# A change to a kernel

A Trainium2 kernel in Tile for eight cores. Each change is traced through the code before it is run; then its result is given, and at the end why.

## The inputs

From the reference program:

~~~python
D_MODEL = 1024
BATCH = 1
SEQ = 1024
DEPTH = 2
A_HEADS = 8
A_HEAD_DIM = 64
A_WIDTH = A_HEADS * A_HEAD_DIM
IDX_HEADS = 8
IDX_DIM = 64
TOPK_MAX = 256
Q_BLOCK = 128
REL_BUCKETS = 32
REL_MAX_DIST = 128
B_HEADS = 4
B_KEY_DIM = 64
B_VAL_DIM = 128
B_KEY_WIDTH = B_HEADS * B_KEY_DIM
B_VAL_WIDTH = B_HEADS * B_VAL_DIM
GATE_RANK = 16
GATE_NORMALIZER = 16.0
GLA_CHUNK = 64
LRU_WIDTH = D_MODEL
LRU_BLOCKS = 4
LRU_BLOCK_DIM = LRU_WIDTH // LRU_BLOCKS
CONV_WIDTH = 4
LRU_C = 8.0
EPS = 1e-6
N_EVEN = (DEPTH + 1) // 2
N_ODD = DEPTH // 2
EVEN_SPLIT_SIZES = (
    A_WIDTH, A_WIDTH, A_WIDTH, A_WIDTH,
    IDX_HEADS * IDX_DIM, IDX_DIM, IDX_HEADS,
    B_KEY_WIDTH, B_KEY_WIDTH, B_VAL_WIDTH,
    B_VAL_WIDTH, GATE_RANK,
)
EVEN_IN = sum(EVEN_SPLIT_SIZES)
MIX_WIDTH_EVEN = A_WIDTH + B_VAL_WIDTH
kernel_name = "hybrid_dsa_gla_rglru_sandwich"
_drawn_inputs = setup_float32
def setup_float32(seed: int = 0) -> dict:
    key = jax.random.key(0)
    ks = jax.random.split(key, 20)
    f32 = jnp.float32
    def nrm(k, shape, scale):
        return jax.random.normal(k, shape, f32) * scale
    u = jax.random.uniform(ks[16], (N_ODD, LRU_WIDTH), f32, 0.9, 0.999)
    a0 = u ** (1.0 / LRU_C)
    return {
        'x': nrm(ks[0], (BATCH, SEQ, D_MODEL), 1.0),
        'rel_bias': nrm(ks[1], (REL_BUCKETS, A_HEADS), 0.2),
        'pre_norm': 1.0 + nrm(ks[2], (DEPTH, D_MODEL), 0.05),
        'post_norm': 1.0 + nrm(ks[3], (DEPTH, D_MODEL), 0.05),
        'even_w_in': nrm(ks[4], (N_EVEN, D_MODEL, EVEN_IN), D_MODEL ** -0.5),
        'even_gate_w2': nrm(ks[5], (N_EVEN, GATE_RANK, B_KEY_WIDTH), GATE_RANK ** -0.5),
        'even_gate_b2': nrm(ks[6], (N_EVEN, B_KEY_WIDTH), 0.1),
        'even_w_out': nrm(ks[7], (N_EVEN, MIX_WIDTH_EVEN, D_MODEL), MIX_WIDTH_EVEN ** -0.5),
        'odd_w_in': nrm(ks[8], (N_ODD, D_MODEL, 2 * LRU_WIDTH), D_MODEL ** -0.5),
        'odd_conv_w': nrm(ks[9], (N_ODD, CONV_WIDTH, LRU_WIDTH), CONV_WIDTH ** -0.5),
        'odd_conv_b': nrm(ks[10], (N_ODD, LRU_WIDTH), 0.02),
        'odd_w_a': nrm(ks[11], (N_ODD, LRU_BLOCKS, LRU_BLOCK_DIM, LRU_BLOCK_DIM), LRU_BLOCK_DIM ** -0.5),
        'odd_b_a': nrm(ks[12], (N_ODD, LRU_WIDTH), 0.02),
        'odd_w_x': nrm(ks[13], (N_ODD, LRU_BLOCKS, LRU_BLOCK_DIM, LRU_BLOCK_DIM), LRU_BLOCK_DIM ** -0.5),
        'odd_b_x': nrm(ks[14], (N_ODD, LRU_WIDTH), 0.02),
        'odd_lambda': jnp.log(a0) - jnp.log1p(-a0),
        'odd_w_out': nrm(ks[15], (N_ODD, LRU_WIDTH, D_MODEL), LRU_WIDTH ** -0.5),
    }
def setup_float32(seed=0):
    import zlib
    import numpy as np
    out = dict(_drawn_inputs(seed))
    spreads = {}
    factors = {'rel_bias': 3.087, 'odd_b_a': 22.387, 'odd_b_x': 8.0}
    for name, (base, spread) in spreads.items():
        noise = np.random.default_rng([zlib.crc32(name.encode()), seed]).standard_normal(out[name].shape)
        drawn = base * np.exp(spread * noise) if base else spread * noise
        out[name] = __import__('jax').numpy.asarray(drawn.astype(out[name].dtype))
    for name, factor in factors.items():
        out[name] = (out[name] * factor).astype(out[name].dtype)
    return out
def setup_inputs():
    return {k: jnp.asarray(v).astype(jnp.bfloat16) for k, v in setup_float32(0).items()}
~~~

## The kernel

This version passes the check below. Parts that the changes do not touch are left out, as marked.

~~~python
import contextlib
import math
import numpy as np
import ml_dtypes
import concourse.bass as bass
from concourse import mybir
dt = mybir.dt
A = mybir.AluOpType
F = mybir.ActivationFunctionType
X = mybir.AxisListType.X
BF, FP = dt.bfloat16, dt.float32
GROUPS = [list(range(8))]
NEG = -1.0e30
TOPK = 256.0
N_BISECT = 11
BIGNEG = -1.0e25
def input_shard_spec():
    return {"x": (None, ("core_a", "core_b", "hbm"), None)}
def _bucket(n):
    n = np.maximum(n, 0)
    nf = np.maximum(n, 1).astype(np.float32)
    large = 16 + (np.log(nf / np.float32(16)) / np.float32(math.log(8.0)) * np.float32(16)).astype(np.int32)
    return np.where(n < 16, n, np.minimum(large, 31))
def _consts():
    bf = ml_dtypes.bfloat16
    p = np.arange(128)
    j = np.arange(2048)
    cmask = np.where(j[None, :] - 1024 <= p[:, None], 0.0, BIGNEG).astype(bf)
    ident = np.eye(128, dtype=np.float32).astype(bf)
    jj = np.arange(384)
    d = jj - 127
# ... lines 32 to 37 left out
    pm = (np.arange(8)[None, :] < np.arange(8)[:, None]).astype(np.float32)
    return cmask, ident, oneh.astype(bf), pm
def kernel(tc, ins, outs):
    nc = tc.nc
# ... lines 42 to 49 left out
    pid_dve = nc.vector.partition_id()
    x_d = ins["x"]
    w_in = ins["even_w_in"]
    ET = mybir.EngineType
    es = contextlib.ExitStack()
    with es:
        P = es.enter_context(tc.sbuf_pool(name="main", bufs=1))
        W2 = es.enter_context(tc.sbuf_pool(name="work", bufs=2))
        PS = es.enter_context(tc.psum_pool(name="ps", bufs=1))
        DR = es.enter_context(tc.tile_pool(name="dr", bufs=1, space=bass.MemoryType.DRAM))
        es.enter_context(tc.manual_schedule(engines={ET.SP, ET.PE, ET.Activation, ET.DVE}))
        stage = [None]
        def T(shape, dtype, name, **k):
            return P.tile(shape, dtype, name=name, **k)
        def L(shape, dtype, name, **k):
            return stage[0].tile(shape, dtype, name=name, **k)
        es0 = contextlib.ExitStack()
        stage[0] = es0.enter_context(tc.sbuf_pool(name="layer0", bufs=1))
        def big(name):
            return PS.tile([128, 1024], FP, name=name, tag="big", bufs=2)
        def sm(name, shape=(128, 512), dtype=FP):
            return PS.tile(list(shape), dtype, name=name, tag="sm", bufs=4)
        def after(load, inst):
            tc.add_manual_dep(load.ins, inst.ins.name,
                              mybir.DependencyInfo(mybir.DependencyClass.Sync, mybir.DependencyReason.DATA), reason="load order")
        def behind(inst, first):
            tc.add_manual_dep(inst.ins, first.ins.name,
                              mybir.DependencyInfo(mybir.DependencyClass.NoSync, mybir.DependencyReason.DATA), reason="issue order")
        def load(dst, src):
            return nc.sync.dma_start(out=dst, in_=src)
        def load2(dst, src):
            return nc.scalar.dma_start(out=dst, in_=src)
        def wsl(lo, hi):
            return w_in[0, :, lo:hi].rearrange("(k p) f -> p k f", p=128)
        x = T([128, 1024], BF, "x")
        load(x[:], x_d[0, :, :])
        ident = T([128, 128], BF, "ident")
        load(ident[:], ident_d[:, :])
        prm = T([56, 128], BF, "prm")
        load2(prm[0:16, :], ins["pre_norm"][:, :].rearrange("l (k p) -> (l k) p", p=128))
        w_ik = L([128, 8, 72], BF, "w_ik")
        load(w_ik[:], wsl(2560, 2632))
        w_lr = L([128, 8, 16], BF, "w_lr")
        load(w_lr[:], wsl(4168, 4184))
        w2 = L([17, 256], BF, "w2")
        load2(w2[0:16, :], ins["even_gate_w2"][0, :, :])
        load2(w2[16:17, :], ins["even_gate_b2"][0:1, :])
        relb = L([32, 8], BF, "relb")
        load2(relb[:], ins["rel_bias"][:, :])
        oneh = L([32, 384], BF, "oneh")
        load2(oneh[:], oneh_d[:, :])
        load2(prm[16:24, :], ins["odd_lambda"][0, :].rearrange("(k p) -> k p", p=128))
        load2(prm[24:56, :], ins["odd_conv_w"][0].rearrange("j (k p) -> (j k) p", p=128))
        WQ = T([128, 8, 1024], BF, "WQ", tag="WQ")
        load(WQ[:, :, 512:1024], wsl(2048, 2560))
        pm = T([128, 8], FP, "pm")
        load(pm[:], pm_d[bass.ds(pid_sp, 1), :].partition_broadcast(128))
        cmask = L([128, 1024], BF, "cmask", tag="cm")
# ... lines 108 to 122 left out
        nc.vector.memset(wt[:], 0.0)
        def warm(n, size=128, when=None):
            pw = sm("pw")
            for i in range(n):
                mm = nc.tensor.matmul(pw[:, 0:size], lhsT=wt[:, 0:128], rhs=wt[:, 0:size], start=True, stop=True)
                if i == 0 and when is not None:
                    after(mm, when)
        ident32 = T([128, 128], FP, "ident32")
        nc.gpsimd.tensor_copy(ident32[:], ident[:])
        ones32 = T([128, 128], FP, "ones32")
        nc.gpsimd.memset(ones32[:], 1.0)
# ... lines 134 to 140 left out
        def rstd_of(ss, n, name):
            v = T([128, ss.shape[1]], FP, name + "v")
            r = T([128, ss.shape[1]], FP, name + "r")
            nc.gpsimd.tensor_scalar(out=v[:], in0=ss[:], scalar1=1.0 / n, scalar2=1e-6, op0=A.mult, op1=A.add)
            last_pow[0] = nc.gpsimd.tensor_tensor(out=r[:], in0=v[:], in1=mhalf[:].to_broadcast(list(ss.shape)), op=A.pow)
            return r
        def rstd2(src, name, scale=1.0):
            sa = T([128, 2], FP, name + "s")
            nc.scalar.activation(junk[:, 0:512], src[:, 0:512], F.Square, scale=scale / 32.0, accum_out=sa[:, 0:1])
            nc.vector.tensor_tensor_reduce(out=junk[:, 512:1024], in0=src[:, 512:1024], in1=src[:, 512:1024], scale=scale * scale / 1024.0, scalar=0.0,
                                           op0=A.mult, op1=A.add, accum_out=sa[:, 1:2])
            v = T([128, 1], FP, name + "v")
            rr = T([128, 1], FP, name + "r")
            nc.gpsimd.tensor_scalar(out=v[:], in0=sa[:, 0:1], scalar1=sa[:, 1:2], scalar2=1e-6, op0=A.add, op1=A.add)
            last_pow[0] = nc.gpsimd.tensor_tensor(out=rr[:], in0=v[:], in1=mhalf[:], op=A.pow)
            return rr
        def transposed(src, wcol, name, act=True):
            dst = T([128, 8, 128], BF, name, tag=name)
            for hf in range(2):
                pt = sm("pt" + name, (128, 4, 128), BF)
                for q in range(4):
                    k = hf * 4 + q
                    nc.tensor.transpose(pt[:, q, :], src[:, k * 128:(k + 1) * 128], ident[:])
                if hf == 0 or not act:
                    sl = slice(hf * 4, hf * 4 + 4)
                    nc.vector.tensor_tensor(out=dst[:, sl, :], in0=pt[:], in1=wcol[:, sl].unsqueeze(2).to_broadcast([128, 4, 128]), op=A.mult)
                else:
                    for q in range(4):
                        nc.scalar.activation(dst[:, 4 + q, :], pt[:, q, :], F.Copy, scale=wcol[:, 4 + q:5 + q])
            return dst
        streams = iter(range(100))
        def allgather(dst, src):
            with tc.high_priority(), tc.collective(replica_groups=GROUPS, shared_outs=[dst], sems=1, stream=next(streams)) as cc:
                (r,) = cc.sems
                inc = cc.remote_dma_broadcast_einops(dst, src, remote_sem=r, repeat="R p f -> S p R f")
                cc.wait_inc(r, inc, acquire=[dst])
        r0 = rstd2(x, "r0")
        pow0 = last_pow[0]
# ... lines 179 to 263 left out
        WK = T([128, 8, 1024], BF, "WK", tag="WK")
        ld_k = load(WK[:, :, 0:512], wsl(512, 1024))
        after(ld_k, ev_graw)
        Ge = DR.tile([8, 384], BF, name="Ge")
        load(Ge[:], Gexp[:])
        Gd = DR.tile([8, 384], BF, name="Gd")
# ... lines 270 to 279 left out
        def acc(h, hf):
            nc.tensor.matmul(psc[hf][:, 0:512], lhsT=dg[:, h, :], rhs=rls[hf, h][:], start=(h == 0), stop=(h == 7))
        def mask(hf):
            nc.tensor.matmul(psc[hf][:, 0:512], lhsT=ident[:], rhs=cmask[:, hf * 512:(hf + 1) * 512], start=False, stop=True, skip_group_check=True)
        amax2 = T([128, 2], FP, "amax2")
        def accs(u):
            hf, h2 = u
            acc(2 * h2, hf)
            acc(2 * h2 + 1, hf)
            if h2 == 3:
                nc.vector.tensor_reduce(out=amax2[:, hf:hf + 1], in_=psc[hf][:, 0:512], axis=X, op=A.max, apply_absolute_value=True)
            if h2 == 3 and hf == 0:
                nc.vector.tensor_scalar(out=amax2[:, 0:1], in0=amax2[:, 0:1], scalar1=1e-12, scalar2=None, op0=A.max)
        units = [(hf, h2) for hf in range(2) for h2 in range(4)]
        for n, (hf, h2) in enumerate(units):
            for par in range(2):
# ... lines 296 to 298 left out
                rl = W2.tile([128, 512], BF, name="rl", tag="rl", bufs=4)
# ... lines 300 to 316 left out
        def k_chunk(c):
            for k in range(8):
                nc.tensor.matmul(pk[:, c, :], lhsT=WK[:, k, c * 128:(c + 1) * 128], rhs=xnT[:, k, :], start=(k == 0), stop=(k == 7))
# ... lines 320 to 326 left out
        for hf in range(2):
            nc.scalar.activation(s32[:, hf * 512:(hf + 1) * 512], psc[hf][:, 0:512], F.Copy, scale=rn[:], bias=0.5)
        KG = L([128, 8, 512], BF, "KG")
# ... lines 330 to 388 left out
        nc.tensor.matmul(pGc[:, 0, :], lhsT=usb[:, 0:128], rhs=sp[:], start=True, stop=True)
        nc.tensor.matmul(pGc[:, 1, :], lhsT=usb[:, 128:256], rhs=sp[:], start=True, stop=True)
        eq = L([128, 256], FP, "eq")
        ek = L([128, 256], FP, "ek")
        et = L([128, 256], FP, "et")
        nc.scalar.activation(et[:], pGc[:, 1, :], F.Exp)
        nc.scalar.activation(eq[:], pGc[:, 0, :], F.Exp)
        ev_ek = nc.scalar.activation(ek[:], pGc[:, 0, :], F.Exp, scale=-1.0)
        pgt = sm("pgt", (128, 2, 2))
        for p2 in range(2):
            nc.tensor.matmul(pgt[:, p2, :], lhsT=sp[:, p2 * 128:(p2 + 1) * 128], rhs=usb[:, 256:258], start=True, stop=True)
        U_own = L([128, 130], FP, "U_own")
        nc.scalar.copy(U_own[:, 128:130], pgt[:, :, 0])
# ... lines 402 to 404 left out
        def q_chunk(c):
            for k in range(8):
                nc.tensor.matmul(pq[:, c, :], lhsT=WQ[:, k, c * 128:(c + 1) * 128], rhs=xnT[:, k, :], start=(k == 0), stop=(k == 7))
# ... lines 408 to 410 left out
        q_chunk(3)
        qT = L([128, 4, 128], BF, "qT")
        ev_qT = nc.scalar.copy(qT[:], pq[:])
        pv = sm("pv", (128, 8, 64))
        for k in range(8):
            nc.tensor.matmul(pv[:], lhsT=xnT[:, k, :], rhs=WK[:, k, 512:1024], start=(k == 0), stop=(k == 7))
        nc.scalar.copy(v1v[:, :, 0:64], pv[:])
        VG = L([128, 8, 520], BF, "VG")
# ... lines 419 to 425 left out
        E = [L([128, 9, 4, 128], BF, "Ea"), L([128, 9, 4, 128], BF, "Eb")]
        for one in E:
            behind(nc.gpsimd.memset(one[:, 0], 0.0), pow0)
        def e_block(j):
            pl = big("pl")
            for par in range(2):
                for h2 in range(4):
                    b0 = par * 64
                    nc.tensor.matmul(pl[:, par * 512 + h2 * 128:par * 512 + (h2 + 1) * 128], lhsT=KG[b0:b0 + 64, j, h2 * 128:(h2 + 1) * 128],
                                     rhs=qT[b0:b0 + 64, h2, :], start=True, stop=True)
            for par in range(2):
                ev = nc.scalar.activation(E[par][:, 1 + j].rearrange("p a b -> p (a b)"), pl[:, par * 512:(par + 1) * 512], F.Exp, scale=0.125)
            return ev
        ev_e0 = e_block(0)
        w_ag = L([128, 8, 512], BF, "w_ag")
# ... lines 441 to 449 left out
        kt_ = nc.gpsimd.tensor_tensor(out=kt[:], in0=qk[:, 256:512], in1=et[:], op=A.mult)
        qd = L([128, 256], BF, "qd")
        kd = L([128, 256], BF, "kd")
        bis9 = bisect(1, kt_)
        qd_ = nc.gpsimd.tensor_tensor(out=qd[:], in0=qk[:, 0:256], in1=eq[:], op=A.mult)
        behind(qd_, bis9)
        bis10 = bisect(1, qd_)
        behind(nc.gpsimd.tensor_tensor(out=kd[:], in0=qk[:, 256:512], in1=ek[:], op=A.mult), bis10)
        sel = select()
        e_block(2)
        e_block(3)
        pbv = sm("pbv")
        for k in range(8):
            nc.tensor.matmul(pbv[:], lhsT=xnT[:, k, :], rhs=w_b[:, k, 512:1024], start=(k == 0), stop=(k == 7))
        bv = L([128, 512], BF, "bv")
        nc.scalar.copy(bv[:], pbv[:])
        e_block(4)
        e_block(5)
        pqd = sm("pqd", (128, 4, 128), BF)
        for c in range(2):
            nc.tensor.transpose(pqd[:, c, :], qd[:, c * 128:(c + 1) * 128], ident[:])
            nc.tensor.transpose(pqd[:, 2 + c, :], kd[:, c * 128:(c + 1) * 128], ident[:])
        pU = sm("pU", (128, 2, 128))
        for h in range(4):
            r0_ = (h % 2) * 64
            nc.tensor.matmul(pU[r0_:r0_ + 64, h // 2, :], lhsT=kt[:, h * 64:(h + 1) * 64], rhs=bv[:, h * 128:(h + 1) * 128],
                             start=True, stop=True)
        nc.scalar.copy(U_own[:, 0:128].bitcast(BF), pU[:].rearrange("p a b -> p (a b)"))
        UG = L([128, 8, 130], FP, "UG")
        allgather(UG[:], U_own[:])
        ev_e6 = e_block(6)
        e_block(7)
        band = E[1][:, bass.ds(pid_pool, 2)]
        nc.gpsimd.tensor_tensor(out=band, in0=band, in1=Tb[:, :, 1::2, ::-1], op=A.mult)
        band = E[0][:, bass.ds(pid_dve, 2)]
        nc.vector.tensor_tensor(out=band, in0=band, in1=Tb[:, :, 0::2, ::-1], op=A.mult)
        w_bg = L([128, 8, 512], BF, "w_bg")
        ld_bg = load(w_bg[:], wsl(3656, 4168))
        after(ld_bg, ev_e6)
        w_o = L([128, 8, 1024], BF, "w_o", tag="WB")
        wo_src = ins["even_w_out"][0].rearrange("(k p) f -> p k f", p=128)
        load(w_o[:, 0:4], wo_src[:, 0:4])
        load(w_o[:, 4:8], wo_src[:, 4:8])
        np0 = T([128, 1024], BF, "npost0")
        load(np0[:], ins["post_norm"][0:1, :].partition_broadcast(128))
        w_xr = T([128, 8, 1024], BF, "w_xr", tag="WQ")
        def odd_half(dst, hf, lo_):
            load(dst[:, :, hf * 512:(hf + 1) * 512], ins["odd_w_in"][0, :, lo_ + hf * 512:lo_ + (hf + 1) * 512].rearrange("(k p) f -> p k f", p=128))
        for hf in range(2):
            odd_half(w_xr, hf, 0)
        w_g = T([128, 8, 1024], BF, "w_g", tag="WK")
        for hf in range(2):
            odd_half(w_g, hf, 1024)
        def gate_mm(wt, name):
            pg = sm("pg" + name)
            for k in range(8):
                nc.tensor.matmul(pg[:], lhsT=xnT[:, k, :], rhs=wt[:, k, :], start=(k == 0), stop=(k == 7))
            return pg
        def gate_act(pg, name):
            th = L([128, 512], BF, "th" + name)
            nc.scalar.activation(th[:], pg[:], F.Tanh, scale=0.5)
            return th
        def gate_mul(pg, th, name):
            s = L([128, 512], FP, "sg" + name)
            nc.vector.scalar_tensor_tensor(out=s[:], in0=th[:], scalar=1.0, in1=pg[:], op0=A.add, op1=A.mult)
            return s
        warm(16)
        selT = L([128, 8, 128], BF, "selT", tag="dg")
        for hf in range(2):
            pselT = sm("pselT", (128, 4, 128), BF)
            for c in range(4):
                nc.tensor.transpose(pselT[:, c, :], sel[:, (hf * 4 + c) * 128:(hf * 4 + c + 1) * 128], ident[:])
            if hf == 0:
                nc.scalar.copy(selT[:, 0:4], pselT[:])
            else:
                nc.vector.tensor_copy(selT[:, 4:8], pselT[:])
        warm(3)
        pga = gate_mm(w_ag, "a")
        mixin = L([128, 1024], BF, "mixin")
        pavs = [sm("pav0", (128, 4, 65)), sm("pav1", (128, 4, 65))]
        rsum = T([128, 8], FP, "rsum")
        def gated(h):
            nc.vector.scalar_tensor_tensor(out=mixin[:, h * 64:(h + 1) * 64], in0=pavs[h % 2][:, h // 2, 0:64], scalar=rsum[:, h:h + 1],
                                           in1=sag[:, h * 64:(h + 1) * 64], op0=A.mult, op1=A.mult)
        def attend(h):
            par, h2 = h % 2, h // 2
            Pt = W2.tile([128, 8, 128], BF, name="Pt", tag="Pt", bufs=3)
            nc.vector.tensor_tensor(out=Pt[:], in0=E[par][:, 1:9, h2, :], in1=selT[:], op=A.mult)
            for c in range(8):
                nc.tensor.matmul(pavs[par][:, h2, :], lhsT=Pt[:, c, :], rhs=VG[:, c, h * 65:(h + 1) * 65],
                                 start=(c == 0), stop=(c == 7))
        okc = T([128, 2], FP, "okc")
        def in_range(par):
            o1 = T([128, 4], FP, f"o1{par}")
            o2 = T([128, 4], FP, f"o2{par}")
            nc.vector.tensor_scalar(out=o1[:], in0=pavs[par][:, :, 64], scalar1=1e-15, scalar2=None, op0=A.is_ge)
            nc.vector.tensor_scalar(out=o2[:], in0=pavs[par][:, :, 64], scalar1=1e30, scalar2=None, op0=A.is_le)
            nc.vector.tensor_tensor_reduce(out=o2[:], in0=o1[:], in1=o2[:], scale=1.0, scalar=0.0, op0=A.mult, op1=A.add, accum_out=okc[:, par:par + 1])
        attend(0)
        gm = T([128, 2, 8], FP, "gm")
# ... lines 550 to 556 left out
        for p2 in range(2):
            nc.scalar.activation(wE[:, p2, :], cum[:, p2, :], F.Exp, scale=-1.0, bias=tot[:, p2:p2 + 1])
        qkT = L([128, 4, 128], BF, "qkT")
        nc.scalar.copy(qkT[:], pqd[:])
        AT0 = L([128, 4, 128], BF, "AT0")
        for par in range(2):
            pA = sm("pA", (128, 2, 128))
            b0 = par * 64
            for g in range(2):
                nc.tensor.matmul(pA[:, g, :], lhsT=qkT[b0:b0 + 64, 2 + g, :], rhs=qkT[b0:b0 + 64, g, :], start=True, stop=True)
            nc.scalar.copy(AT0[:, par::2, :], pA[:])
        AT = L([128, 4, 128], BF, "AT")
# ... lines 569 to 573 left out
        US = L([128, 7, 2, 128], BF, "US")
        nc.gpsimd.tensor_tensor(out=US[:, 0:4], in0=UG[:, 0:4, 0:128].bitcast(BF).rearrange("p j (a v) -> p j a v", a=2),
                                in1=wS[:, 0:4].unsqueeze(3).to_broadcast([128, 4, 2, 128]), op=A.mult)
        for j in range(4, 7):
            for p2 in range(2):
                nc.scalar.activation(US[:, j, p2, :], UG[:, j, p2 * 64:(p2 + 1) * 64].bitcast(BF), F.Copy, scale=wS[:, j, p2:p2 + 1])
        for h in (4, 6):
            attend(h)
# ... lines 582 to 587 left out
        for j in range(7):
            nc.tensor.matmul(pS[:], lhsT=ident[:], rhs=US[:, j], start=(j == 0), stop=(j == 6))
        Sb = L([128, 4, 128], BF, "Sb")
        behind(nc.gpsimd.memset(Sb[:], 0.0), pow0)
# ... lines 592 to 594 left out
        attend(7)
        po = [sm("po0", (128, 2, 128)), sm("po1", (128, 2, 128))]
        for h in range(4):
            nc.tensor.matmul(po[h // 2][:, h % 2, :], lhsT=AT[:, h, :], rhs=bv[:, h * 128:(h + 1) * 128], start=True, stop=False)
            nc.tensor.matmul(po[h // 2][:, h % 2, :], lhsT=qkT[:, h // 2, :], rhs=Sb[:, h, :], start=False, stop=True)
        nc.vector.reciprocal(rsum[:, 0::2], pavs[0][:, :, 64])
        sbg = gate_mul(pgb, thb, "b")
        for h in (0, 2, 4, 6):
            gated(h)
# ... lines 604 to 609 left out
        for h in range(4):
            nc.scalar.activation(junk[:, 0:128], po[h // 2][:, h % 2, :], F.Square, scale=2.0 / 128.0 ** 0.5, accum_out=ssh[:, h:h + 1])
        nc.vector.tensor_scalar(out=ssh[:], in0=ssh[:], scalar1=256e-6, scalar2=None, op0=A.add)
        rh = T([128, 4], FP, "rh")
        nc.gpsimd.tensor_tensor(out=rh[:], in0=ssh[:], in1=mhalf[:].to_broadcast([128, 4]), op=A.pow)
        mT = T([128, 8, 128], BF, "mT", tag="xT")
        def mixin_T(half):
            pta = sm("pta", (128, 4, 128), BF)
            for q in range(4):
                k = half * 4 + q
                nc.tensor.transpose(pta[:, q, :], mixin[:, k * 128:(k + 1) * 128], ident[:])
            nc.scalar.copy(mT[:, half * 4:half * 4 + 4, :], pta[:])
        mixin_T(0)
        pok = sm("pok", (1, 1))
        nc.tensor.matmul(pok[:], lhsT=okc[:, 0:1], rhs=onec[:], start=True, stop=False)
        nc.tensor.matmul(pok[:], lhsT=okc[:, 1:2], rhs=onec[:], start=False, stop=False)
        nc.tensor.matmul(pok[:], lhsT=rbok[:], rhs=onec[0:32, :], start=False, stop=True)
        flag = T([1, 1], dt.int32, "flag")
        nc.vector.tensor_scalar(out=flag[:], in0=pok[:], scalar1=1279.5, scalar2=None, op0=A.is_lt)
        unsafe = nc.values_load(flag[0:1, 0:1], engines=[ET.PE, ET.DVE, ET.Activation, ET.SP], min_val=0, max_val=1)
        ea = E[0][:].rearrange("p a b c -> p (a b c)")
        eb = E[1][:].rearrange("p a b c -> p (a b c)")
        lg = ea[:, 0:2304].bitcast(FP)
        trf = ea[:, 2304:4352].rearrange("p (h t) -> p h t", h=8)
        Pf = eb[:, 0:1024]
        PfT = eb[:, 1024:2048].rearrange("p (c q) -> p c q", c=8)
        msk = eb[:, 2304:4352].bitcast(FP)
        mx = T([128, 1], FP, "mx")
        rs = T([128, 1], FP, "rs")
        for grp in range(2):
            with tc.If(unsafe > 0):
                if grp == 0:
                    load(trf, raw_band)
                    nc.vector.memset(lg[:, 0:128], 0.0)
                    nc.vector.tensor_scalar(out=msk, in0=sel[:], scalar1=-1.0, scalar2=-NEG, op0=A.add, op1=A.mult)
                fb = sm("fb")
                ptf = fb[:].bitcast(BF).rearrange("p (c q) -> p c q", c=8)
                for h in range(grp * 4, grp * 4 + 4):
                    b0, h2 = (h % 2) * 64, h // 2
                    plf = big("plf")
                    for hf in range(2):
                        nc.tensor.matmul(plf[:, hf * 512:(hf + 1) * 512], lhsT=qT[b0:b0 + 64, h2, :],
                                         rhs=KG[b0:b0 + 64, hf * 4:hf * 4 + 4, h2 * 128:(h2 + 1) * 128], start=True, stop=True)
                    nc.scalar.activation(lg[:, 128:1152], plf[:], F.Copy, scale=0.125)
                    win = lg[:, bass.ds(pid_dve * 128, 256)]
                    nc.vector.tensor_tensor(out=win, in0=win, in1=trf[:, h, ::-1], op=A.add)
                    nc.vector.tensor_tensor(out=lg[:, 128:1152], in0=lg[:, 128:1152], in1=msk, op=A.add)
                    nc.vector.tensor_reduce(out=mx[:], in_=lg[:, 128:1152], axis=X, op=A.max)
                    nc.vector.tensor_scalar(out=mx[:], in0=mx[:], scalar1=-1.0, scalar2=None, op0=A.mult)
                    nc.scalar.activation(Pf, lg[:, 128:1152], F.Exp, bias=mx[:])
                    for c in range(8):
                        nc.tensor.transpose(ptf[:, c, :], Pf[:, c * 128:(c + 1) * 128], ident[:])
                    nc.scalar.copy(PfT, ptf)
                    pvf = fb[:, 0:65]
                    for c in range(8):
                        nc.tensor.matmul(pvf, lhsT=PfT[:, c, :], rhs=VG[:, c, h * 65:(h + 1) * 65], start=(c == 0), stop=(c == 7))
                    nc.vector.reciprocal(rs[:], pvf[:, 64:65])
                    nc.vector.scalar_tensor_tensor(out=mixin[:, h * 64:(h + 1) * 64], in0=pvf[:, 0:64], scalar=rs[:],
                                                   in1=sag[:, h * 64:(h + 1) * 64], op0=A.mult, op1=A.mult)
                if grp == 1:
                    mixin_T(0)
        for h in range(4):
            hs = slice(512 + h * 128, 512 + (h + 1) * 128)
            nc.vector.scalar_tensor_tensor(out=mixin[:, hs], in0=po[h // 2][:, h % 2, :], scalar=rh[:, h:h + 1], in1=sbg[:, h * 128:(h + 1) * 128], op0=A.mult, op1=A.mult)
        pm01 = [big("pmix0"), big("pmix1")]
        warm(4)
        for order in ((0, 1, 2, 3), (4, 5, 6, 7)):
            if order[0]:
                mixin_T(1)
            for hf in range(2):
                for k in order:
                    nc.tensor.matmul(pm01[hf][:, 0:512], lhsT=mT[:, k, :], rhs=w_o[:, k, hf * 512:(hf + 1) * 512],
                                     start=(k == 0), stop=(k == 7))
        es0.close()
        stage[0] = es.enter_context(tc.sbuf_pool(name="layer1", bufs=1, reuse_waits="tile"))
        b8 = L([8, 3, 128], BF, "b8")
        for i, n in enumerate(["odd_conv_b", "odd_b_a", "odd_b_x"]):
            load(b8[:, i, :], ins[n][0, :].rearrange("(k p) -> k p", p=128))
        def bias(dst, i, hf):
            nc.tensor.matmul(dst[:], lhsT=b8[:, i, :], rhs=ident[0:8, hf * 4:hf * 4 + 4].unsqueeze(2).to_broadcast([8, 4, 128]), start=True, stop=False,
                             skip_group_check=True)
        w_ax = L([128, 2, 8, 256], BF, "w_ax")
        load(w_ax[:, 0], ins["odd_w_a"][0].rearrange("n (k p) e -> p (n k) e", p=128))
        load(w_ax[:, 1], ins["odd_w_x"][0].rearrange("n (k p) e -> p (n k) e", p=128))
        w_oo = L([128, 8, 1024], BF, "w_oo")
        load(w_oo[:], ins["odd_w_out"][0].rearrange("(k p) f -> p k f", p=128))
        np1 = L([128, 1024], BF, "npost1")
        load(np1[:], ins["post_norm"][1:2, :].partition_broadcast(128))
        H2 = [slice(0, 512), slice(512, 1024)]
        def sumsq2(srcs, name, scale=1.0):
            sa = T([128, 2], FP, name + "s")
            for i, one in enumerate(srcs):
                nc.scalar.activation(junk[:, H2[i]], one, F.Square, scale=scale / 32.0, accum_out=sa[:, i:i + 1])
            v = T([128, 1], FP, name + "v")
            rr = T([128, 1], FP, name + "r")
            nc.gpsimd.tensor_scalar(out=v[:], in0=sa[:, 0:1], scalar1=sa[:, 1:2], scalar2=1e-6, op0=A.add, op1=A.add)
            nc.gpsimd.tensor_tensor(out=rr[:], in0=v[:], in1=mhalf[:], op=A.pow)
            return rr
        rp0 = sumsq2([pm01[0][:, 0:512], pm01[1][:, 0:512]], "rp0")
        pn = L([128, 1024], FP, "pn", tag="pn")
        x1b = T([128, 1024], BF, "x1b", tag="xn")
        for hf in range(2):
            nc.vector.tensor_tensor(out=pn[:, H2[hf]], in0=pm01[hf][:, 0:512], in1=np0[:, H2[hf]], op=A.mult)
        for hf in range(2):
            nc.vector.scalar_tensor_tensor(out=x1b[:, H2[hf]], in0=pn[:, H2[hf]], scalar=rp0[:], in1=x[:, H2[hf]], op0=A.mult, op1=A.add)
        r1 = sumsq2([x1b[:, H2[0]], x1b[:, H2[1]]], "r1")
        hT = T([128, 8, 128], BF, "hT1", tag="hT1")
        for hf in range(2):
            pt = sm("pthT1", (128, 4, 128), BF)
            for q in range(4):
                k = hf * 4 + q
                nc.tensor.transpose(pt[:, q, :], x1b[:, k * 128:(k + 1) * 128], ident[:])
            nc.vector.tensor_tensor(out=hT[:, hf * 4:hf * 4 + 4, :], in0=pt[:],
                                    in1=npre[:, 1, hf * 4:hf * 4 + 4].unsqueeze(2).to_broadcast([128, 4, 128]), op=A.mult)
        R1 = T([128, 128], FP, "R1")
        dr1 = T([128, 128], FP, "dr1")
        XR = L([128, 8, 131], BF, "XR")
        pxs = []
        def px_half(hf):
            px = sm("px", (128, 4, 128))
            pxs.append(px)
            for q in range(4):
                i = hf * 4 + q
                for k in range(8):
                    nc.tensor.matmul(px[:, q, :], lhsT=w_xr[:, k, i * 128:(i + 1) * 128], rhs=hT[:, k, :], start=(k == 0), stop=(k == 7))
        px_half(0)
        nc.vector.tensor_scalar(out=dr1[:], in0=ident32[:], scalar1=r1[:], scalar2=None, op0=A.mult)
        pR = sm("pR", (128, 128))
        nc.tensor.matmul(pR[:], lhsT=ones32[:], rhs=dr1[:], start=True, stop=True)
        nc.scalar.copy(R1[:], pR[:])
        px_half(1)
        R4 = R1[:].unsqueeze(1).to_broadcast([128, 4, 128])
        for hf in range(2):
            nc.vector.tensor_tensor(out=XR[:, hf * 4:hf * 4 + 4, 3:131], in0=pxs[hf][:], in1=R4, op=A.mult)
        tails = T([128, 8, 3], BF, "tails")
        nc.vector.tensor_copy(tails[:], XR[:, :, 128:131])
        HB = T([128, 9, 24], BF, "HB")
        nc.gpsimd.memset(HB[:, 0, :], 0.0)
        allgather(HB[:, 1:9, :], tails[:].rearrange("p a b -> p (a b)"))
        hn = T([128, 8, 128], BF, "hn", tag="xT")
        for hf in range(2):
            nc.vector.tensor_tensor(out=hn[:, hf * 4:hf * 4 + 4], in0=hT[:, hf * 4:hf * 4 + 4], in1=R4, op=A.mult)
        sgT = L([128, 8, 128], FP, "sgT")
        def g_half(hf):
            pgx = sm("pgx", (128, 4, 128))
            for q in range(4):
                i = hf * 4 + q
                for k in range(8):
                    nc.tensor.matmul(pgx[:, q, :], lhsT=w_g[:, k, i * 128:(i + 1) * 128], rhs=hn[:, k, :], start=(k == 0), stop=(k == 7))
            return pgx
        def g_act(hf, pgx):
            thg = L([128, 4, 128], FP, "thg", tag="thg", bufs=2)
            nc.scalar.activation(thg[:], pgx[:], F.Tanh, scale=0.5)
            return thg
        def g_mul(hf, pgx, thg):
            nc.vector.scalar_tensor_tensor(out=sgT[:, hf * 4:hf * 4 + 4, :], in0=thg[:], scalar=1.0, in1=pgx[:], op0=A.add, op1=A.mult)
# ... lines 766 to 768 left out
        pgx0 = g_half(0)
        thg0 = g_act(0, pgx0)
        XC = L([128, 8, 128], BF, "XC")
        warm(6)
        pcs = []
        for hf in range(2):
# ... lines 775 to 777 left out
        for hf in range(2):
            pc = pcs[hf]
            for q in range(4):
                i = hf * 4 + q
                for j in range(4):
                    nc.tensor.matmul(pc[:, q, :], lhsT=cd[:, j * 8 + i, :], rhs=XR[:, i, j:j + 128], start=False, stop=(j == 3), skip_group_check=True)
            nc.scalar.copy(XC[:, hf * 4:hf * 4 + 4, :], pc[:])
        g_mul(0, pgx0, thg0)
        AA = L([128, 8, 128], FP, "AA")
        UU = L([128, 8, 128], FP, "UU")
        LS = T([128, 8], FP, "LS")
        CS = T([128, 2, 8], FP, "CS")
        hraw = L([128, 8, 128], FP, "hraw", tag="hr")
        gates = []
        for hf in range(2):
            pr = sm("pr", (128, 4, 128))
            pi = sm("pi", (128, 4, 128))
            for wi, pp in ((0, pr), (1, pi)):
                bias(pp, 1 + wi, hf)
                for q in range(4):
                    i = hf * 4 + q
                    n, eh = i // 2, i % 2
                    for kk_ in range(2):
                        nc.tensor.matmul(pp[:, q, :], lhsT=w_ax[:, wi, 2 * n + kk_, eh * 128:(eh + 1) * 128], rhs=XC[:, 2 * n + kk_, :],
                                         start=False, stop=(kk_ == 1), skip_group_check=True)
            gates.append((pr, pi))
        ws, tls = [], []
        for hf in range(2):
            sl = slice(hf * 4, hf * 4 + 4)
            pr, pi = gates[hf]
            tr = L([128, 4, 128], FP, "tr", tag="tr", bufs=2)
            ti = L([128, 4, 128], FP, "ti", tag="ti", bufs=2)
            nc.scalar.activation(tr[:], pr[:], F.Tanh, scale=0.5)
            la = L([128, 4, 128], FP, "la", tag="la", bufs=2)
            for q in range(4):
                i = hf * 4 + q
                nc.vector.scalar_tensor_tensor(out=la[:, q, :], in0=tr[:, q, :], scalar=1.0, in1=lam4[:, i:i + 1].to_broadcast([128, 128]),
                                               op0=A.add, op1=A.mult, accum_out=LS[:, i:i + 1])
            nc.scalar.activation(ti[:], pi[:], F.Tanh, scale=0.5)
            nc.scalar.activation(AA[:, sl, :], la[:], F.Exp)
            tl = L([128, 4, 128], FP, "tl", tag="tl", bufs=2)
            nc.scalar.activation(tl[:], la[:], F.Tanh, scale=-0.5)
            nc.vector.scalar_tensor_tensor(out=ti[:], in0=ti[:], scalar=1.0, in1=XC[:, sl, :], op0=A.add, op1=A.mult)
            nc.vector.scalar_tensor_tensor(out=ti[:], in0=AA[:, sl, :], scalar=1.0, in1=ti[:], op0=A.add, op1=A.mult)
            ws.append(ti)
            tls.append(tl)
        nc.scalar.activation(CS[:, 0, :], LS[:], F.Exp)
        pgx1 = g_half(1)
        thg1 = g_act(1, pgx1)
        for hf in range(2):
            sl = slice(hf * 4, hf * 4 + 4)
            mu = L([128, 4, 128], FP, "mu", tag="mu", bufs=2)
            nc.scalar.activation(mu[:], tls[hf][:], F.Sqrt, scale=0.25)
            if hf == 0:
                nc.vector.tensor_tensor(out=UU[:, sl, :], in0=ws[hf][:], in1=mu[:], op=A.mult)
            else:
                nc.gpsimd.tensor_tensor(out=UU[:, sl, :], in0=ws[hf][:], in1=mu[:], op=A.mult)
            for i in range(hf * 4, hf * 4 + 4):
                nc.vector.tensor_tensor_scan(out=hraw[:, i, :], data0=AA[:, i, :], data1=UU[:, i, :], initial=0.0, op0=A.mult, op1=A.add)
        cs_ = nc.vector.tensor_copy(CS[:, 1, :], hraw[:, :, 127])
        CG = T([128, 8, 16], FP, "CG")
        allgather(CG[:], CS[:].rearrange("p a b -> p (a b)"))
        g_mul(1, pgx1, thg1)
        cgv = CG[:].rearrange("p j (b i) -> p b i j", b=2)
        ca = T([128, 8, 8], FP, "ca")
        ch = T([128, 8, 8], FP, "ch")
        nc.vector.tensor_tensor(out=ca[:], in0=cgv[:, 0], in1=pmA[:].unsqueeze(1).to_broadcast([128, 8, 8]), op=A.mult)
        nc.vector.tensor_tensor(out=ch[:], in0=cgv[:, 1], in1=pm[:].unsqueeze(1).to_broadcast([128, 8, 8]), op=A.mult)
        nc.vector.tensor_tensor(out=ca[:], in0=ca[:], in1=pmC[:].unsqueeze(1).to_broadcast([128, 8, 8]), op=A.add)
        hc = T([128, 8, 8], FP, "hc")
        nc.vector.tensor_tensor_scan(out=hc[:].rearrange("p a b -> p (a b)"), data0=ca[:].rearrange("p a b -> p (a b)"),
                                     data1=ch[:].rearrange("p a b -> p (a b)"), initial=0.0, op0=A.mult, op1=A.add)
        hh = L([128, 8, 128], FP, "hh", tag="hr")
        yT = L([128, 8, 128], BF, "yT")
        warm(11, 512, cs_)
        pf = [sm("pf0"), sm("pf1")]
        for i in range(8):
            nc.vector.tensor_tensor_scan(out=hh[:, i, :], data0=AA[:, i, :], data1=UU[:, i, :], initial=hc[:, i, 7:8], op0=A.mult, op1=A.add)
            eng = nc.vector if i in (3, 7) else nc.gpsimd
            eng.tensor_tensor(out=yT[:, i, :], in0=hh[:, i, :], in1=sgT[:, i, :], op=A.mult)
            for hf in range(2):
                nc.tensor.matmul(pf[hf][:], lhsT=yT[:, i, :], rhs=w_oo[:, i, hf * 512:(hf + 1) * 512], start=(i == 0), stop=(i == 7))
        rf = sumsq2([pf[0][:], pf[1][:]], "rpf", 0.5)
        pn1 = L([128, 1024], FP, "pn1", tag="pn")
        for hf in range(2):
            nc.vector.scalar_tensor_tensor(out=pn1[:, H2[hf]], in0=pf[hf][:], scalar=0.5, in1=np1[:, H2[hf]], op0=A.mult, op1=A.mult)
        fin = L([128, 1024], BF, "fin")
        nc.vector.scalar_tensor_tensor(out=fin[:], in0=pn1[:], scalar=rf[:], in1=x1[:], op0=A.mult, op1=A.add)
        FA = L([128, 8, 1024], BF, "FA")
# ... lines 867 to 870 left out
~~~

## The check

Each version is built for the chip and then run in the instruction-level simulator with its race detector on. The run must end, and the outputs must be finite and agree with the reference within bounds. A version can fail by a data race, a semaphore race, a deadlock, NaN or inf, wrong values, a read of memory that it has not written, or a refusal by the build. The simulator fills memory that was never written with NaN and refuses most reads of bytes that still belong to an earlier tile. Tile gives a tile its slot at its first write; tiles of one tag take their slots in the order in which the code first writes them, while other ready work may be reordered; a deadlock over slots is found when the kernel is built. The race detector takes semaphore waits and drains, with what follows from them, as order. Queue order serves between TensorE's matmuls and transposes, except in the row-tile case below; on another engine it does not order a compute instruction's write after an earlier compute instruction's read, whatever the distance. It also counts as data races, when nothing orders them, two engines on one PSUM bank and 32-partition quadrant, reads included; two matmuls from different row tiles of one tiling mode into one bank and quadrant; and two Pool instructions in which different Q7 cores both read or both write the same 16 partitions, the cores being counted from each operand's start partition. A wait on an engine's compute instruction covers its earlier compute instructions. Most reads of SBUF or PSUM bytes last written under another tensor's name are refused, padding included.

## Change 1, to the kernel above

~~~diff
--- before.py
+++ after.py
@@ -77,8 +77,8 @@
                               mybir.DependencyInfo(mybir.DependencyClass.NoSync, mybir.DependencyReason.DATA), reason="issue order")
         def load(dst, src):
             return nc.sync.dma_start(out=dst, in_=src)
-        def load2(dst, src):
-            return nc.scalar.dma_start(out=dst, in_=src)
+        def load2(dst, src, eng=nc.gpsimd):
+            return eng.dma_start(out=dst, in_=src)
         def wsl(lo, hi):
             return w_in[0, :, lo:hi].rearrange("(k p) f -> p k f", p=128)
         x = T([128, 1024], BF, "x")
@@ -86,13 +86,13 @@
         ident = T([128, 128], BF, "ident")
         load(ident[:], ident_d[:, :])
         prm = T([56, 128], BF, "prm")
-        load2(prm[0:16, :], ins["pre_norm"][:, :].rearrange("l (k p) -> (l k) p", p=128))
+        load2(prm[0:16, :], ins["pre_norm"][:, :].rearrange("l (k p) -> (l k) p", p=128), nc.scalar)
         w_ik = L([128, 8, 72], BF, "w_ik")
         load(w_ik[:], wsl(2560, 2632))
         w_lr = L([128, 8, 16], BF, "w_lr")
         load(w_lr[:], wsl(4168, 4184))
         w2 = L([17, 256], BF, "w2")
-        load2(w2[0:16, :], ins["even_gate_w2"][0, :, :])
+        load2(w2[0:16, :], ins["even_gate_w2"][0, :, :], nc.scalar)
         load2(w2[16:17, :], ins["even_gate_b2"][0:1, :])
         relb = L([32, 8], BF, "relb")
         load2(relb[:], ins["rel_bias"][:, :])
@@ -465,10 +465,6 @@
         nc.scalar.copy(bv[:], pbv[:])
         e_block(4)
         e_block(5)
-        pqd = sm("pqd", (128, 4, 128), BF)
-        for c in range(2):
-            nc.tensor.transpose(pqd[:, c, :], qd[:, c * 128:(c + 1) * 128], ident[:])
-            nc.tensor.transpose(pqd[:, 2 + c, :], kd[:, c * 128:(c + 1) * 128], ident[:])
         pU = sm("pU", (128, 2, 128))
         for h in range(4):
             r0_ = (h % 2) * 64
@@ -477,6 +473,10 @@
         nc.scalar.copy(U_own[:, 0:128].bitcast(BF), pU[:].rearrange("p a b -> p (a b)"))
         UG = L([128, 8, 130], FP, "UG")
         allgather(UG[:], U_own[:])
+        pqd = sm("pqd", (128, 4, 128), BF)
+        for c in range(2):
+            nc.tensor.transpose(pqd[:, c, :], qd[:, c * 128:(c + 1) * 128], ident[:])
+            nc.tensor.transpose(pqd[:, 2 + c, :], kd[:, c * 128:(c + 1) * 128], ident[:])
         ev_e6 = e_block(6)
         e_block(7)
         band = E[1][:, bass.ds(pid_pool, 2)]
@@ -619,14 +619,28 @@
                 k = half * 4 + q
                 nc.tensor.transpose(pta[:, q, :], mixin[:, k * 128:(k + 1) * 128], ident[:])
             nc.scalar.copy(mT[:, half * 4:half * 4 + 4, :], pta[:])
+        pm01 = [big("pmix0"), big("pmix1")]
+        def mix(half):
+            for hf in range(2):
+                for k in range(half * 4, half * 4 + 4):
+                    nc.tensor.matmul(pm01[hf][:, 0:512], lhsT=mT[:, k, :], rhs=w_o[:, k, hf * 512:(hf + 1) * 512], start=(k == 0), stop=(k == 7),
+                                     skip_group_check=True)
+        warm(4, 512)
         mixin_T(0)
+        warm(2, 512)
         pok = sm("pok", (1, 1))
         nc.tensor.matmul(pok[:], lhsT=okc[:, 0:1], rhs=onec[:], start=True, stop=False)
         nc.tensor.matmul(pok[:], lhsT=okc[:, 1:2], rhs=onec[:], start=False, stop=False)
         nc.tensor.matmul(pok[:], lhsT=rbok[:], rhs=onec[0:32, :], start=False, stop=True)
         flag = T([1, 1], dt.int32, "flag")
         nc.vector.tensor_scalar(out=flag[:], in0=pok[:], scalar1=1279.5, scalar2=None, op0=A.is_lt)
-        unsafe = nc.values_load(flag[0:1, 0:1], engines=[ET.PE, ET.DVE, ET.Activation, ET.SP], min_val=0, max_val=1)
+        for h in range(4):
+            hs = slice(512 + h * 128, 512 + (h + 1) * 128)
+            nc.vector.scalar_tensor_tensor(out=mixin[:, hs], in0=po[h // 2][:, h % 2, :], scalar=rh[:, h:h + 1], in1=sbg[:, h * 128:(h + 1) * 128],
+                                           op0=A.mult, op1=A.mult)
+        mix(0)
+        unsafe = nc.values_load(flag[0:1, 0:1], engines=[ET.PE, ET.DVE, ET.Activation, ET.SP], min_val=0, max_val=1,
+                                skip_runtime_bounds_check_because="a comparison wrote it: 0 or 1")
         ea = E[0][:].rearrange("p a b c -> p (a b c)")
         eb = E[1][:].rearrange("p a b c -> p (a b c)")
         lg = ea[:, 0:2304].bitcast(FP)
@@ -646,11 +660,11 @@
                 ptf = fb[:].bitcast(BF).rearrange("p (c q) -> p c q", c=8)
                 for h in range(grp * 4, grp * 4 + 4):
                     b0, h2 = (h % 2) * 64, h // 2
-                    plf = big("plf")
                     for hf in range(2):
-                        nc.tensor.matmul(plf[:, hf * 512:(hf + 1) * 512], lhsT=qT[b0:b0 + 64, h2, :],
-                                         rhs=KG[b0:b0 + 64, hf * 4:hf * 4 + 4, h2 * 128:(h2 + 1) * 128], start=True, stop=True)
-                    nc.scalar.activation(lg[:, 128:1152], plf[:], F.Copy, scale=0.125)
+                        plf = pm01[hf][:, 512:1024]
+                        nc.tensor.matmul(plf, lhsT=qT[b0:b0 + 64, h2, :],
+                                         rhs=KG[b0:b0 + 64, hf * 4:hf * 4 + 4, h2 * 128:(h2 + 1) * 128], start=True, stop=True, skip_group_check=True)
+                        nc.scalar.activation(lg[:, 128 + hf * 512:640 + hf * 512], plf, F.Copy, scale=0.125)
                     win = lg[:, bass.ds(pid_dve * 128, 256)]
                     nc.vector.tensor_tensor(out=win, in0=win, in1=trf[:, h, ::-1], op=A.add)
                     nc.vector.tensor_tensor(out=lg[:, 128:1152], in0=lg[:, 128:1152], in1=msk, op=A.add)
@@ -668,18 +682,10 @@
                                                    in1=sag[:, h * 64:(h + 1) * 64], op0=A.mult, op1=A.mult)
                 if grp == 1:
                     mixin_T(0)
-        for h in range(4):
-            hs = slice(512 + h * 128, 512 + (h + 1) * 128)
-            nc.vector.scalar_tensor_tensor(out=mixin[:, hs], in0=po[h // 2][:, h % 2, :], scalar=rh[:, h:h + 1], in1=sbg[:, h * 128:(h + 1) * 128], op0=A.mult, op1=A.mult)
-        pm01 = [big("pmix0"), big("pmix1")]
-        warm(4)
-        for order in ((0, 1, 2, 3), (4, 5, 6, 7)):
-            if order[0]:
-                mixin_T(1)
-            for hf in range(2):
-                for k in order:
-                    nc.tensor.matmul(pm01[hf][:, 0:512], lhsT=mT[:, k, :], rhs=w_o[:, k, hf * 512:(hf + 1) * 512],
-                                     start=(k == 0), stop=(k == 7))
+                    mix(0)
+        mixin_T(1)
+        mix(1)
+        warm(11, 512)
         es0.close()
         stage[0] = es.enter_context(tc.sbuf_pool(name="layer1", bufs=1, reuse_waits="tile"))
         b8 = L([8, 3, 128], BF, "b8")
@@ -748,7 +754,7 @@
         allgather(HB[:, 1:9, :], tails[:].rearrange("p a b -> p (a b)"))
         hn = T([128, 8, 128], BF, "hn", tag="xT")
         for hf in range(2):
-            nc.vector.tensor_tensor(out=hn[:, hf * 4:hf * 4 + 4], in0=hT[:, hf * 4:hf * 4 + 4], in1=R4, op=A.mult)
+            nc.gpsimd.tensor_tensor(out=hn[:, hf * 4:hf * 4 + 4], in0=hT[:, hf * 4:hf * 4 + 4], in1=R4, op=A.mult)
         sgT = L([128, 8, 128], FP, "sgT")
         def g_half(hf):
             pgx = sm("pgx", (128, 4, 128))
@@ -823,13 +829,12 @@
             tls.append(tl)
         nc.scalar.activation(CS[:, 0, :], LS[:], F.Exp)
         pgx1 = g_half(1)
-        thg1 = g_act(1, pgx1)
         for hf in range(2):
             sl = slice(hf * 4, hf * 4 + 4)
             mu = L([128, 4, 128], FP, "mu", tag="mu", bufs=2)
             nc.scalar.activation(mu[:], tls[hf][:], F.Sqrt, scale=0.25)
             if hf == 0:
-                nc.vector.tensor_tensor(out=UU[:, sl, :], in0=ws[hf][:], in1=mu[:], op=A.mult)
+                uu_ = nc.vector.tensor_tensor(out=UU[:, sl, :], in0=ws[hf][:], in1=mu[:], op=A.mult)
             else:
                 nc.gpsimd.tensor_tensor(out=UU[:, sl, :], in0=ws[hf][:], in1=mu[:], op=A.mult)
             for i in range(hf * 4, hf * 4 + 4):
@@ -837,6 +842,7 @@
         cs_ = nc.vector.tensor_copy(CS[:, 1, :], hraw[:, :, 127])
         CG = T([128, 8, 16], FP, "CG")
         allgather(CG[:], CS[:].rearrange("p a b -> p (a b)"))
+        thg1 = g_act(1, pgx1)
         g_mul(1, pgx1, thg1)
         cgv = CG[:].rearrange("p j (b i) -> p b i j", b=2)
         ca = T([128, 8, 8], FP, "ca")
@@ -849,7 +855,7 @@
                                      data1=ch[:].rearrange("p a b -> p (a b)"), initial=0.0, op0=A.mult, op1=A.add)
         hh = L([128, 8, 128], FP, "hh", tag="hr")
         yT = L([128, 8, 128], BF, "yT")
-        warm(11, 512, cs_)
+        warm(19, 512, uu_)
         pf = [sm("pf0"), sm("pf1")]
         for i in range(8):
             nc.vector.tensor_tensor_scan(out=hh[:, i, :], data0=AA[:, i, :], data1=UU[:, i, :], initial=hc[:, i, 7:8], op0=A.mult, op1=A.add)
~~~

### Trace

1. Hunks in order.
   - `load2` gains `eng=nc.gpsimd`. The `prm[0:16]` and `w2[0:16]` loads keep `nc.scalar`; `w2[16:17]`, `relb`, `oneh`, `prm[16:24]` and `prm[24:56]` move to the Pool queue.
   - `pqd` (tag "sm") moves behind `pU` and the `UG` allgather.
   - `pm01` (tag "big", two slots) and `mix(half)` come before the flag. `warm(4, 512)` and `warm(2, 512)` surround `mixin_T(0)`. The scaling of `mixin[:, 512:1024]` from `po` moves above `values_load`, which gets a skip argument.
   - In the `If`, `plf` becomes `pm01[hf][:, 512:1024]`, the copy into `lg` is split, and `mix(0)` follows the second `mixin_T(0)`.
   - After the `If`: `mixin_T(1)`, `mix(1)`, `warm(11, 512)`.
   - `hn` goes to Pool; `thg1` moves behind the `CG` allgather; `warm(19, 512, uu_)` replaces `warm(11, 512, cs_)`.

2. `load2`: the default is evaluated at the `def`, where `nc` is bound. The moved transfers are plain copies of bf16 into bf16 tiles, and the Trainium skill's DMA page lists plain DMAs issued from GpSimd as software-generated and legal. Can the parts of one tile be mixed up? `prm` rows 0–15 come from ACT, 16–23 and 24–55 from Pool: disjoint and together all 56. `w2` rows 0–15 and 16 make 17. Tile gives a reader waits on each writer, whatever queue it used. Further uses of `load2` may sit in lines 108 to 122, left out; nothing is concluded about them.

3. `pqd` order. Tag "sm" was first written pbv, pqd, pU; now pbv, pU, pqd. PE order is now: pU (needs `kt`, `bv`), then transposes of `qd` and `kd`, then `e_block(6)`. `qd`, `kd` are Pool products behind `bis9` and `bis10`; `sel` was emitted earlier. Could the transposes wait on something that PE must do afterwards? Their inputs are `qk`, `eq`, `ek`, all from PSUM tiles filled before. `pU` is freed by the ACT copy into `U_own`, whose input is earlier on PE. `pqd` stays live to the copy into `qkT` in both versions, so the later pressure is the same: one slot. No cycle arises.

4. The slots of "sm" around the new warms. Before `mixin_T(0)` the live ones are `po0`, `po1`, plus two that `pav0`, `pav1` or left-out tiles held. New sequence: pw, pta, pw, pok. The first `pw` wants the slot that `pta` would have wanted; its releases are reads on DVE, fed by `attend` matmuls earlier on PE. `pw` itself is freed by PE work alone, `pta` by the ACT copy into `mT`. Even with two rotating slots: pw takes one, pta the other, the second pw the first one back, pok then pta's or pw's. Does `pok` need `po` to leave? No, although DVE now places the `po` products after `flag`. `flag` needs `pok`, `pok` needs no `po` release. The chain is acyclic. `wt` carries 512 columns, as the passing 512-wide warm shows by its slice `wt[:, 0:size]`.

5. `mix`, safe path. `pm01[hf]` is [128,1024] fp32, 4 KiB, two banks; `pm01[0][:, 0:512]` is the first bank of its slot exactly (2048 bytes). `mix(0)`: hf=0, k=0 start True, k=1,2,3 start False; same for hf=1. `mix(1)`: k=4,5,6 start False, k=7 stop True. Nothing else starts in these banks between: warms, `pta`, `pok` lie in "sm" slots. By the PSUM rules of the Trainium skill the bits stay set, so k=4 adds. The sum has all eight k. Operands: `mT[:, 0:4]` written by `mixin_T(0)`, `mT[:, 4:8]` by `mixin_T(1)`, before their readers; `w_o` is loaded above on SP.

6. `mix(0)` inside the `If`. Does the second run double the first? At k=0 start is True again, so the bank's bits are cleared and the first product overwrites; k=1..3 add; `mix(1)` then adds to the corrected half. In group 0 no rerun happens, yet the group 1 branch uses the same `unsafe`, so the correction always follows. `mixin_T(0)` rewrites `mT[:, 0:4]` after the first `mix(0)` read it: a write-after-read from ACT on PE which Tile's access history covers.

7. `plf` sharing. Formerly each head got a fresh "big" tile; a third or fourth one would now find both slots with `pm01`, but none is requested. For h=0, b0=0: hf=0 writes the second bank of `pm01[0]`, ACT copies it to `lg[:, 128:640]`; hf=1 uses `pm01[1]`, copied to `lg[:, 640:1152]`. h=1 has b0=64, another row tile in the same bank. Is queue order all there is between them? The h=0 copy waits for the h=0 matmul, and the h=1 matmul must wait for that copy before overwriting, so a semaphore chain lies between. The h=3 to h=4 step across the two `If`s has the same ACT read between. `start=True` clears that second bank only; the `mix` bank has its own bits. Columns 512:1024 are unread on the safe path, since `sumsq2` and `pn` take 0:512.

8. The `po` scaling moved up. It writes `mixin[:, 512:1024]`; the `If` writes `mixin[:, 0:512]`. `rh` comes from Pool, `sbg` from `gate_mul`, both written above. One PSUM input each. ACT's Square reads of `po` and these DVE reads share a bank, which Tile serializes. `fb` in the `If` may now take a `po` slot; its first write waits on that DVE read. `pm01`'s own first write waits for the release of earlier "big" users by their readers, above on ACT. The skipped bounds check removes a check, not a wait: `flag` is 0 or 1 by `A.is_lt`, and `values_load` still reads it.

9. Removed waits: the old `warm(4)` and the old loops after the `If` carried no ordering for others. `mixin_T(1)` still waits on DVE for its four column blocks. `warm(11, 512)` uses "sm" and reads `wt`, so closing `es0` is unaffected.

10. `hn` on Pool: `hT` and `R1` are SBUF, the broadcast view is a free-dimension step of 0, output bf16 in SBUF; no PSUM. All operands start at partition 0, so core k keeps partitions 16k to 16k+15, and the neighbouring `HB` memset agrees. Its slot under "xT" held `mT`, last read by `mix(1)`; the release wait now goes to Pool instead of DVE. `g_half(0)` waits on Pool.

11. The tail. `thg1` behind the gather: ACT does both Sqrt, then Tanh on `pgx1`. `pgx1` stays in its slot until `g_mul(1)`, after `cs_` on DVE as before. `warm(19, 512, uu_)` needs one further slot; the gates' four were freed by `tr`, `ti` reads. `uu_` is bound at hf=0, before use, and depends on `ws[0]` and `mu`, whose PE sources precede. `pf0`, `pf1` take two more: at most four. `thg` has two buffers for two tiles.

12. Weighing. No fault of values, order, space or slots was found. The riskiest new access is the row-tile-alternating `plf` in one bank per `hf`, closed by `nc.scalar.activation(lg[:, 128 + hf * 512:640 + hf * 512], plf, ...)`; next is the repeated `mix(0)`, closed by `start=(k == 0)`. What remains open is unprinted `load2` users and the Pool queue's dealings with the gathers. The forecast is a pass.

Verdict before the run: it passes the check (chance of passing: 80 in 100).

### Result

The version passed the check.

## Why change 1 passed

A near version deadlocked:

~~~text
concourse.bass_interp.DeadlockException: Deadlock detected!
Tile plf_1126 (needed by I-1121, BassTileConditionalBlock from kernel.py::654) is waiting for a slot of tag 'big' of pool 'ps' (bufs=2); all of that tag's slots are held by pmix0_1079, pmix1_1080.
If the tiles on a line above must be live at the same time, raise bufs= for their tag or give some of them another tag.
Core 0, ins I-1238, BassTileConditionalBlock from kernel.py::654 deadlocked waiting for instruction I-1174, InstMatmult from kernel.py::679 to complete in instruction I-1238
[cut]
~~~

From that version to this one:

~~~diff
--- before.py
+++ after.py
@@ -661,9 +661,9 @@
                 for h in range(grp * 4, grp * 4 + 4):
                     b0, h2 = (h % 2) * 64, h // 2
-                    plf = big("plf")
                     for hf in range(2):
-                        nc.tensor.matmul(plf[:, hf * 512:(hf + 1) * 512], lhsT=qT[b0:b0 + 64, h2, :],
-                                         rhs=KG[b0:b0 + 64, hf * 4:hf * 4 + 4, h2 * 128:(h2 + 1) * 128], start=True, stop=True)
-                    nc.scalar.activation(lg[:, 128:1152], plf[:], F.Copy, scale=0.125)
+                        plf = pm01[hf][:, 512:1024]
+                        nc.tensor.matmul(plf, lhsT=qT[b0:b0 + 64, h2, :],
+                                         rhs=KG[b0:b0 + 64, hf * 4:hf * 4 + 4, h2 * 128:(h2 + 1) * 128], start=True, stop=True, skip_group_check=True)
+                        nc.scalar.activation(lg[:, 128 + hf * 512:640 + hf * 512], plf, F.Copy, scale=0.125)
                     win = lg[:, bass.ds(pid_dve * 128, 256)]
                     nc.vector.tensor_tensor(out=win, in0=win, in1=trf[:, h, ::-1], op=A.add)
~~~

The place most likely to break is the fallback inside `with tc.If(unsafe > 0):`. The change allocates `pm01 = [big("pmix0"), big("pmix1")]` above the two conditional blocks, because `mix(0)` now runs before them. Tag "big" has `bufs=2`, so both slots are held until the reads of `pm01` in `sumsq2` and `pn`, which come after the blocks.

The near version kept `plf = big("plf")` in the block. Its message says so directly: `plf_1126` waits for a slot of tag 'big', and "all of that tag's slots are held by pmix0_1079, pmix1_1080". The block cannot start until a slot frees, and the slots free only after code behind the block: a cycle.

The line that prevents it is `plf = pm01[hf][:, 512:1024]`, which asks for no slot. It is sound for values too. Each `pm01` tile is 4 KiB per partition, two banks; `mix` uses columns 0:512 and `plf` the other bank, so by the PSUM rules in the Trainium skill its `start=True` clears no bit of the mix sums. The repeated `mix(0)` in the second group starts again with `start=(k == 0)`, so it replaces the half sum. The slot rule comes from the message, the bank rule from the skill.

On a chip. No chip run of this version is shown, and a pass in the simulator leaves that open.

The trace in hindsight. Step 7 decided it: "a third or fourth one would now find both slots with `pm01`, but none is requested." That is the near version's fault and its cure.

Step 4 is loose rather than shown: its "Even with two rotating slots" rests on a guess about which slots left-out lines hold, since tag "sm" has four. Step 12 ranks the row-tile alternation of `plf` as the riskiest access, above the slot count; the near run shows that the slot count was what broke.

The pass settles the open doubts for the simulator: the "sm" order in steps 3 and 4, Pool loads in step 2 and the tail in step 11. Steps 2 and 4 touch left-out lines.

To carry over. When a change moves the allocation of long-lived tiles above a conditional block, count the slots of their tag against every tile that the block itself requests, and check that reused parts of a held PSUM tile lie in another bank than a sum still open.
